# A change to a kernel

A Trainium2 kernel in Tile. Each change is traced through the code before it is run; then its result is given, and at the end why.

## The inputs

From the reference program:

~~~python
D_MODEL = 1024
BATCH = 1
SEQ = 2048
DEPTH = 1
HEAD_DIM = 64
A_Q_HEADS = 8
A_KV_HEADS = 2
A_WINDOW = 128
B_GROUPS = ((128, 1), (512, 4), (2048, 16))
B_HEADS_PER_GROUP = 8
A_WIDTH = A_Q_HEADS * HEAD_DIM
B_WIDTH = B_HEADS_PER_GROUP * HEAD_DIM
N_BRANCHES = 2
N_BUCKETS = 32
MAX_DISTANCE = 1024
REL_HEADS = A_Q_HEADS + len(B_GROUPS) * B_HEADS_PER_GROUP
PROJ_SIZES = (A_WIDTH, A_KV_HEADS * HEAD_DIM, A_KV_HEADS * HEAD_DIM,
              len(B_GROUPS) * B_WIDTH, len(B_GROUPS) * B_WIDTH, len(B_GROUPS) * B_WIDTH,
              A_WIDTH, B_WIDTH, N_BRANCHES * D_MODEL)
IN_WIDTH = sum(PROJ_SIZES)
EPS = 1e-6
NEG_INF = -1e30
kernel_name = "hybrid_gated_window_dilated_attention_block"
_drawn_inputs = setup_inputs
def setup_inputs(seed: int = 0) -> dict:
    key = jax.random.key(seed)
    ks = jax.random.split(key, 16)
    f32 = jnp.float32
    x = jax.random.normal(ks[0], (BATCH, SEQ, D_MODEL), f32)
    norm_gain = 1.0 + 0.02 * jax.random.normal(ks[1], (DEPTH, D_MODEL), f32)
    w_in = jax.random.normal(ks[2], (DEPTH, D_MODEL, IN_WIDTH), f32) * D_MODEL ** -0.5
    q_norm_a = 1.0 + 0.02 * jax.random.normal(ks[3], (DEPTH, HEAD_DIM), f32)
    k_norm_a = 1.0 + 0.02 * jax.random.normal(ks[4], (DEPTH, HEAD_DIM), f32)
    q_norm_b = 1.0 + 0.02 * jax.random.normal(ks[5], (DEPTH, HEAD_DIM), f32)
    k_norm_b = 1.0 + 0.02 * jax.random.normal(ks[6], (DEPTH, HEAD_DIM), f32)
    sink_a = 0.5 * jax.random.normal(ks[7], (DEPTH, A_Q_HEADS), f32)
    rel_bias = 0.5 * jax.random.normal(ks[8], (N_BUCKETS, REL_HEADS), f32)
    w_branch_a = jax.random.normal(ks[9], (DEPTH, A_WIDTH, D_MODEL), f32) * A_WIDTH ** -0.5
    w_branch_b = jax.random.normal(ks[10], (DEPTH, B_WIDTH, D_MODEL), f32) * B_WIDTH ** -0.5
    b_merge = 0.1 * jax.random.normal(ks[11], (DEPTH, N_BRANCHES, D_MODEL), f32)
    w_out = jax.random.normal(ks[12], (DEPTH, D_MODEL, D_MODEL), f32) * D_MODEL ** -0.5
    return {"x": x, "norm_gain": norm_gain, "w_in": w_in, "q_norm_a": q_norm_a,
            "k_norm_a": k_norm_a, "q_norm_b": q_norm_b, "k_norm_b": k_norm_b,
            "sink_a": sink_a, "rel_bias": rel_bias, "w_branch_a": w_branch_a,
            "w_branch_b": w_branch_b, "b_merge": b_merge, "w_out": w_out}
def setup_inputs(seed=0):
    import zlib
    import numpy as np
    out = dict(_drawn_inputs(seed))
    spreads = {}
    factors = {'norm_gain': 8.0,
     'q_norm_a': 8.0,
     'k_norm_a': 8.0,
     'q_norm_b': 8.0,
     'k_norm_b': 8.0,
     'sink_a': 8.0,
     'rel_bias': 3.027,
     'b_merge': 8.0}
    for name, (base, spread) in spreads.items():
        noise = np.random.default_rng([zlib.crc32(name.encode()), seed]).standard_normal(out[name].shape)
        drawn = base * np.exp(spread * noise) if base else spread * noise
        out[name] = jnp.asarray(drawn.astype(out[name].dtype))
    for name, factor in factors.items():
        out[name] = (out[name] * factor).astype(out[name].dtype)
    return out
~~~

## The kernel

This version passes the check below. Parts that the changes do not touch are left out, as marked.

~~~python
from contextlib import ExitStack
import heapq
import numpy as np
import concourse.bass as bass
import concourse.tile as tile
from concourse import mybir
from concourse.masks import make_identity
F32 = mybir.dt.float32
F16 = mybir.dt.float16
I32 = mybir.dt.int32
U16 = mybir.dt.uint16
BF16 = mybir.dt.bfloat16
AF = mybir.ActivationFunctionType
OP = mybir.AluOpType
AX = mybir.AxisListType
PSUM = bass.MemoryType.PSUM
DRAM = bass.MemoryType.DRAM
# ... lines 18 to 20 left out
NCH = D // 128
# ... lines 22 to 25 left out
PSC = 2.0 ** 14
VSC = 2.0 ** -20
SX = 2.0 ** 10
SE = S + 256
DCS = (3, 1, 5, 0, 4, 2, 7)
NG = 6
BCS = (0, 4, 1, 5, 2, 6, 3, 7)
def unit_order():
    us = [("A", 0, 0)]
    for p in range(4):
        us.append(("B", p, 1))
        if p == 0:
            us.append(("A", 1, 0))
        us.append(("B", p, 2))
        us.append(("B", p, 0))
    return us
UNITS = unit_order()
NU = len(UNITS)
NPAIR = 8 * NU
EVAC = (0.015, 0.025, 0.099)
NORM = (0.028, 0.136, 0.32, 0.626, 0.744, 0.904, 0.962, 1.033, 1.118)
LS = 2.887
LAGS = {'A': (-0.21, 0.002, 0.019, 0.144, 0.276, 0.337, 0.417), 'B': (-0.156, -0.001, 0.042, 0.169, 0.19, 0.379, 0.525)}
LV = {'A': 1.111, 'B': 1.829}
OUT = 0.007
B_LAST = 0.763
DRAIN = 0.8
A_MERGE = (0.085, 0.258, 0.51, 0.671, 1.503, 0.761)
B_MERGE = (-0.037, 0.133, 0.333, 0.507, 0.665, 1.053)
Y_PART = (-0.097, 0.483, 0.709, 0.893, 0.943)
Y_DMA = (-0.097, 0.45, 0.55, 1.05, 1.13, 1.2, 1.25)
Y_MAX_DMA = (0.026, 1.4, 1.45)
GATE = (-0.123, -0.064, 0.329)
W_STEP = (0.4, 0.465, 1.9, 0.445, 4.197, 0.146, 0.342)
W_MAX = (3.762, 3.892)
G_PREP = (5.907, 6.882, 7.102, 7.671, 7.712, 7.812, 7.942)
N_PREP = (6.3, 7.15, 7.753)
B_GAP = (0.4, 0.138, 0.231)
Y_FREE = 0.15
G_LATE = {6: 0.2, 9: 0.2, 7: 0.2}
Y_MAX = (0.026, 0.815, 0.839)
Y_MAX_A = (0.026, 1.9, 1.95)
X_LOAD = (15.23, 15.24, 18.98, 18.99, 23.61, 30.1, 23.62, 30.09, 30.58, 30.56, 30.55, 30.57, 33.96, 32.57, 32.55, 34.01)
X_SQ = (18.89, 18.9, 18.99, 19, 24.3, 30.11, 24.51, 30.24, 30.89, 30.62, 30.62, 30.62, 37.13, 44.55, 39.37, 40.39)
X_GROUPS = {(0,): (19.24, 19.72, False), (1,): (19.75, 19.76, False), (2, 3): (19.9, 20.54, False), (4, 5, 6, 7): (30.37, 30.48, False), (8, 9, 10, 11): (30.9, 33.71, False), (12, 13, 14, 15): (44.56, 44.57, False)}
X_PE = {0: (19.73, 'DVE', 19.74, 21.64, 21.65, 19.74, 19.88, 23.62), 1: (19.86, 'DVE', 19.87, 19.88, 21.57, 19.87, 20.18, 23.03), 2: (22.35, 'POOL', 24.76, 25.84, 26.01, 23.48, 25.57, 26.5), 3: (22.91, 'DVE', 23.58, 26.05, 27.83, 24.49, 26.48, 26.92), 4: (30.49, 'DVE', 32.46, 34.41, 34.42, 30.51, 31.01, 32.55), 5: (30.61, 'DVE', 33.39, 33.47, 38.01, 32.03, 32.32, 34.66), 6: (30.49, 'DVE', 34.23, 35.31, 36.43, 37.5, 37.74, 39.35), 7: (30.49, 'DVE', 30.88, 30.89, 31.06, 31.89, 32.12, 35.04), 10: (36.95, 'POOL', 41.96, 45.01, 49.86, 38.74, 45.56, 45.57), 13: (44.58, 'POOL', 50.78, 53.44, 61.29, 48.12, 64.82, 66.98)}
X_DMA = {8: (37.42, 37.43, 43.39, 43.4), 9: (36.06, 36.07, 39.46, 46.11), 11: (34.85, 36.01, 38.39, 38.4), 12: (45.91, 47.44, 48.36, 51.17), 14: (48.63, 56.1, 63.34, 63.35), 15: (46.56, 62.9, 60.99, 62.9)}
X_GN = 18.97
X_G = {0: [(18.9, 19.5), (18.98, 19.51), (18.99, 19.52), 20.36, 21.01, (22.18, 21.66), (24.66, 24.75)], 1: [(22.79, 23.6), (24.47, 23.69), (24.48, 24.31), 24.64, 24.67, (25.93, 25.62), (26.36, 26.13)], 2: [(34.02, 34.03), (37.02, 41.25), (44.25, 45.42), 47.43, 64.83, (67.54, 81.0), (67.55, 81.01)]}
X_W = {'ld': [32.56, 33.99, 33.97, 33.98], 'wg': [37.1, 37.13, 48.78, 36.57], 'ws': [47.23, 63.91, 63.05, 53.79], 'wsum': 66.92, 'wp': 67.32, 'wh': [71.31, 71.02, 67.33, 67.96], 'wl': [74.9, 77.74, 79.0, 70.09]}
X_BANK = {(0, 0): 's', (0, 1): 's', (1, 0): 's', (1, 1): 'pv', (2, 1): 'pv', (3, 0): 's', (3, 1): 'pv', (2, 0): 's', (4, 1): 's', (7, 0): 'pv', (7, 1): 'pv', (5, 1): 's', (4, 0): 's', (5, 0): 'pv', (6, 0): 's', (6, 1): 's', (10, 1): 's', (10, 0): 'pv', (13, 1): 's', (13, 0): 'pv'}
X_MM = ((24.96, 0, 0, (0,)), (26.37, 1, 0, (0,)), (28.74, 0, 0, (1,)), (34.42, 1, 0, (1,)), (40.35, 0, 1, (0, 1)), (40.36, 1, 1, (0, 1)), (53.58, 0, 2, (0, 1)), (63.4, 1, 2, (0, 1)), (73.93, 0, 3, (0, 1)), (74.84, 1, 3, (0, 1)))
X_EV = {(0, 0): (33.0, 34.18), (0, 1): (35.07, 38.26), (1, 0): (45.63, 45.64), (1, 1): (55.06, 62.89), (2, 0): (66.33, 66.34), (2, 1): (65.75, 65.76), (3, 0): (77.45, 77.47), (3, 1): (77.29, 86.83)}
X_WARM = ((6.01, 46), (19.8, 14), (20.47, 25))
# ... lines 80 to 93 stand in the diff
T_W = (0.3, 5.5, 1.1, 8.5, 0.9, 15.6, 16.1, 17.0, 0.9, 0.8)
T_B = (20.0, 6.5, 1.55, 0.8)
T_BR = (7.0, 0.95, 20.0, 9.0, 34.0)
T_A = (0.3, 0.2, 1.5, 0.8, 1.2)
T_M = (16.0, 14.0, 2.0, 2.0, 1.0)
T_OUT = (0.1, 0.1, 1.431, 2.0)
FILLS = ((2, None, (2, 2, 4, 5)), (3, 0, (8, 9, 10, 12)), (4, 1, (17, 18, 20, 21)), (5, 2, (24, 25, 26, 28)), (6, 4, (40, 41, 42, 44)), (9, 7, (64, 65, 66, 68)), (7, 10, (88, 89, 90, 92)), (8, 13, (116, 116, 118, 118)))
XT_BUFS = 14
RING = 576
KQ_COPY = 0.45
V_SLOTS = 12
PT_BUFS = 4
N_BIAS_A = 384
N_BIAS_B = 256
def block_kernel(tc, x, w_units, w_gate, w_mrg, w_brn, w_out, w_bra, gain, qkg, sink, bias_a, bias_b, b_merge, out):
    nc = tc.nc
    V = nc.vector
    A = nc.scalar
    G = nc.gpsimd
    T = nc.tensor
    es = ExitStack()
    cst = es.enter_context(tc.tile_pool(name="cst", bufs=1))
    xs = ExitStack()
    xp = xs.enter_context(tc.tile_pool(name="xp", bufs=1, side="right"))
    wp = es.enter_context(tc.tile_pool(name="wp", bufs=2))
    us = es.enter_context(tc.tile_pool(name="us", bufs=1))
    pj_p = es.enter_context(tc.tile_pool(name="pj", bufs=2, space=PSUM))
    main = ExitStack()
    sm = main.enter_context(tc.tile_pool(name="sm", bufs=2))
    ubuf = us.tile([128, 192], F32, name="ubuf")
    ucount = [0]
    def ucol():
        ucount[0] += 1
        return ubuf[:, ucount[0] - 1:ucount[0]]
    dr = es.enter_context(tc.tile_pool(name="dr", bufs=1, space=DRAM))
    done = set()
    idf = cst.tile([128, 128], F32, name="idf")
    make_identity(nc, idf[:])
    ones = cst.tile([128, 128], F32, name="ones")
    V.memset(ones[:], 1.0)
    XH = xp.tile([128, NCH, SE], F16, name="XH")
    XL = xp.tile([128, NCH, SE], F16, name="XL")
    gn = cst.tile([128, NCH], F32, name="gn")
    def pow2(mx, name):
        m = sm.tile([128, 1], F32, name="pw_m")
        V.tensor_scalar(m[:], mx, 2.0 ** -14, None, OP.max)
        p = sm.tile([128, 1], F32, name="pw_p")
        V.tensor_scalar(p[:].bitcast(I32), m[:].bitcast(I32), 0x7F800000, None, OP.bitwise_and)
        r = sm.tile([128, 1], F32, name="pw_r")
        V.reciprocal(r[:], p[:])
        s = ucol()
        inv = ucol()
        V.tensor_scalar(s[:], r[:], 2.0 ** 14, None, OP.mult)
        V.tensor_scalar(inv[:], p[:], 2.0 ** -14, None, OP.mult)
        return s, inv
    wtiles, wgs = {}, {}
    def raw_tile():
        return wp.tile([128, NCH, 384], F32, name="wraw", bufs=1)
    def w_load(u, parts=(0, 1, 2, 3)):
        if u not in wtiles:
            wtiles[u] = [raw_tile()]
# ... lines 155 to 188 left out
    def w_square(u, i):
        raw = wtiles[u][0]
        if len(wtiles[u]) == 1:
            wtiles[u] += [wp.tile([128, NCH, 384], F16, name="wh"), wp.tile([128, NCH, 384], F16, name="wl"),
# ... lines 193 to 221 left out
    def w_lo(u, i):
# ... lines 223 to 230 left out
        done.add(("w", u, i))
        if all(("w", u, k) in done for k in range(4)):
            done.add(("w", u))
# ... lines 234 to 269 left out
    zd = [dr.tile([2, S, 132], F32, name=f"zd{p}") for p in range(4)]
    ytd = [dr.tile([128, S], F32, name=f"ytd{c}") for c in range(8)]
    gtd = [dr.tile([128, S], F32, name=f"gtd{c}") for c in range(8)]
    mgd = {k: dr.tile([128, S], F32, name=f"mgd{k}") for k in range(16)}
    xsd = [dr.tile([128, 4, 4, 2, 512], F16, name=f"xsd{p}") for p in range(2)]
    sx = us.tile([128, 7, 2, 512], F16, name="sx")
# ... lines 276 to 284 left out
    def tproj(ps, wh, wl, c0, q, nch=NCH, XHt=XH, XLt=XL, ch0=0):
        for f in tproj_list(ps, wh, wl, c0, q, nch, XHt, XLt, ch0):
            f()
    def tproj_list(ps, wh, wl, c0, q, nch=NCH, XHt=XH, XLt=XL, ch0=0):
# ... lines 289 to 309 left out
    def g_square(c, i=None):
        if len(gw[c]) == 1:
            pool = gp if c > 1 else sp0
            bufs = 1 if c > 1 else 2
            gw[c] += [pool.tile([128, NCH, 128], F16, name="gh", bufs=bufs),
                      pool.tile([128, NCH, 128], F16, name="gl", bufs=bufs),
# ... lines 316 to 335 left out
    def g_lo(c, i=None):
# ... lines 337 to 339 left out
        done.add(("g", c, i))
        if i is None or all(("g", c, k) in done for k in range(2)):
            done.add(("g", c))
    def g_step(c, q):
        assert ("g", c) in done
# ... lines 345 to 348 left out
    def gate_steps(ps, c, q, ih, m):
# ... lines 350 to 360 left out
        def store():
            d = gtd[c] if m is None else mgd[m]
            nc.sync.dma_start(out=d[:, 512 * q:512 * q + 512], in_=th[0][:])
            done.add(("gt", c, q))
        return tanh, gate, store
    heap, seq = [], [0]
    def at(t, f, *args):
        seq[0] += 1
        heapq.heappush(heap, (t, seq[0], f, args))
# ... lines 370 to 374 left out
    def chain(steps):
        steps = sorted(steps, key=lambda e: e[0])
        done = [0]
        def go(k):
            if done[0] < k or steps[k][1](*steps[k][2:]) is False:
                at(now[0] + .04, go, k)
            else:
                done[0] = k + 1
        for k, e in enumerate(steps):
# ... lines 384 to 404 left out
    def x_square(t):
# ... lines 406 to 408 left out
        jk = sp0.tile([128, D], F16, name="jk")
# ... lines 410 to 421 left out
    def x_scale(t, engine):
        if engine == "ACT":
            A.activation(xts[t][:], xts[t][:], AF.Copy, scale=x_norm(t))
        elif engine == "POOL":
# ... lines 426 to 429 left out
    def x_hi_rows(t):
        xhs[t] = [sp0.tile([128, D], F16, name="xrow", bufs=4)[:], xts[t][:, :D // 2].bitcast(F16)]
# ... lines 432 to 434 left out
    def x_turn_rows(t, k):
        nc.sync.dma_start_transpose(out=(XH, XL)[k][:, :, 128 * t:128 * t + 128], in_=xhs[t][k])
        done.add(("x", t, k))
# ... lines 438 to 443 left out
    def x_hi(t, h):
        A.activation(XH[:, 4 * h:4 * h + 4, 128 * t:128 * t + 128], xps[t, h], AF.Copy)
    def x_lo(t, h):
        ts = slice(128 * t, 128 * t + 128)
        V.tensor_tensor(XL[:, 4 * h:4 * h + 4, ts], xps[t, h], XH[:, 4 * h:4 * h + 4, ts], OP.subtract)
        done.add(("x", t, h))
# ... lines 450 to 465 left out
    def warm(n):
        ps = pj_p.tile([128, 512], F32, name="pj")
        v = ones[:].bitcast(F16)
# ... lines 469 to 478 left out
    for t, (b, engine, *steps) in X_PE.items():
        at(b, x_scale, t, engine)
        for k, d in enumerate(steps):
# ... lines 482 to 487 left out
    for t in range(2):
        for k in range(2):
            at(X_END[0] + 1.2 * (2 * t + k), x_again, t, (XH, XL)[k])
# ... lines 491 to 507 left out
    for pos, c, q, halves in X_MM:
# ... lines 509 to 512 left out
        assert ("g", c) in done and all(("x", t, h) in done for i in halves for t in (4 * q + 2 * i, 4 * q + 2 * i + 1) for h in range(2))
        n = 256 * len(halves)
        o = 256 * halves[0]
        mm = [(ch, w, X) for ch in range(NCH) for w, X in ((0, XH), (0, XL), (1, XH))]
        for k, (ch, w, X) in enumerate(mm):
# ... lines 518 to 530 left out
    class Unit:
        def __init__(self, u):
            self.kind, self.idx, self.g = UNITS[u]
            self.u = u
            assert ("w", u) in done
# ... lines 536 to 545 left out
            self.v, self.kq, self.t, self.done = {}, {}, {}, {}
# ... lines 547 to 580 left out
    def subset(X, un, r, c):
        o = (128 * c or S // un.d) - 64 if un.shift else 128 * c
        return xclass((XH, XL)[X], un.g, r)[:, :, o:o + 128]
    ring = wk.tile([128, 6, 2 * RING], F16, name="kq", bufs=1)
    blocks = [0]
    vring = wk.tile([128, V_SLOTS, 2, 130], F16, name="vt", bufs=1)
    vfree = list(range(V_SLOTS))
    G.memset(vring[:, :, :, HD:HD + 1], 2.0 ** -14)
    class Pair:
# ... lines 590 to 593 left out
        def matmuls(self, i):
# ... lines 595 to 597 left out
            h, lo = subset(0, un, r, c), subset(1, un, r, c)
            for ch in range(NCH):
                for lhs, rhs in ((h, un.wh), (h, un.wl), (lo, un.wh)):
# ... lines 601 to 604 left out
        def plan(self, e):
# ... lines 606 to 608 left out
            steps = (self.square, self.stats, self.newton, self.scale, self.gain, self.hi, self.lo, self.swap, self.turn)
# ... lines 610 to 630 left out
        def square(self):
            n = 2 * self.nh * HD
            self.sp = wk.tile([128, 2, 6, 2, HD], F16, name="spl")
# ... lines 634 to 654 left out
        def hi(self):
# ... lines 656 to 658 left out
        def lo(self):
# ... lines 660 to 665 left out
        def turn(self):
            un = self.un
            for i, (r, c) in enumerate(self.subsets):
# ... lines 669 to 675 left out
        def edge(self, r, c, o):
# ... lines 677 to 680 left out
            elif un.n == 4:
                A.activation(ring[:, :, o + 512:o + 576], ring[:, :, o:o + 64], AF.Copy)
                un.kq[r, 4] = ring, o + 512
            else:
                first = wk.tile([128, 6, 64], F16, name="kq0", bufs=1)
# ... lines 686 to 689 left out
    class Item:
        def __init__(self, un, r, i, h0):
# ... lines 692 to 698 left out
            elif n == 1:
# ... lines 700 to 709 left out
        def plan(self, s):
            un = self.un
            steps = (self.room, self.logits, self.maxima, self.exps, self.hi, self.lo, self.turn)
# ... lines 713 to 770 left out
        def hi(self):
            n = 2 * len(self.segs)
            self.sp = wk.tile([128, 1536], F16, name="p2", bufs=3)[:, :256 * n]
            A.activation(self.sp[:, :128 * n], self.pr, AF.Copy, scale=PSC)
        def lo(self):
            n = 2 * len(self.segs)
            V.scalar_tensor_tensor(self.sp[:, 128 * n:], self.pr, PSC, self.sp[:, :128 * n], OP.mult, OP.subtract)
        def turn(self):
            n = 2 * len(self.segs)
            pt = wk.tile([128, 1536], F16, name="pt16", bufs=PT_BUFS)[:, :256 * n]
# ... lines 781 to 783 left out
        def values(self):
            un, n = self.un, len(self.segs)
            self.po = pv_p.tile([128, 2, 72], F32, name="pv")
            for j in range(2):
                vh = 0 if un.kind == "A" else j
                for k, (p, c0, w) in enumerate(((self.ph, 0, HD + 1), (self.ph, 66, HD), (self.pl, 0, HD + 1))):
                    for s, key in enumerate(self.segs):
# ... lines 791 to 796 left out
        def z_load(self):
            un, q = self.un, self.i // 2
            assert all(("z", un.idx, g, r, i) in done for g in (1, 2) for r in range(DIL[g]) for i in range(16 // DIL[g]))
# ... lines 800 to 804 left out
        def out(self, T0):
# ... lines 806 to 813 left out
            elif un.g == 0:
# ... lines 815 to 821 left out
        def z_store(self):
# ... lines 823 to 826 left out
            done.add(("z", un.idx, un.g, self.r, self.i))
    class YPart:
        def __init__(self, chunk, q, y):
            self.chunk, self.q, self.y = chunk, q, y
        def load(self):
            assert ("gt", self.chunk, self.q) in done
# ... lines 833 to 951 left out
    def window(u):
        v = raw_tile()[:].rearrange("p a b -> p (a b)")
# ... lines 954 to 969 left out
    def mg_step(q, k):
        ps = pj_p.tile([128, 512], F32, name="pj")
        assert ("w", NU) in done
# ... lines 973 to 979 left out
                      (t + W_STEP[2] + W_STEP[3] * i, w_square, u + 1, i),
                      (t + W_STEP[4] + W_STEP[3] * i, w_hi, u + 1, i),
                      (t + W_STEP[4] + W_STEP[5] + W_STEP[3] * i, w_lo, u + 1, i)]
        chain(steps + [(t + d, f, u + 1) for d, f in zip(W_MAX, (w_sum, w_pow))])
    for c, u, slots in FILLS:
        for q, k in enumerate(slots):
            fill.setdefault(k, []).append((g_step, c, q))
        if c == 2:
            continue
        t = 8 * u
        at(t + G_PREP[0] - .01, window, u)
        for i in range(2):
            at(t + G_PREP[0] + B_GAP[1] * i, lambda u=u, c=c, i=i: g_load(c, pre[u][0], (i,)))
        chain([(t + G_PREP[1] + .1 * i, g_gain, c, i) for i in range(2)]
              + [(t + d, f, c) for d, f in zip(G_PREP[2:6] + (G_PREP[6] + G_LATE.get(c, 0),), (g_square, g_sum, g_pow, g_hi, g_lo))])
    for k in range(8):
        u = 3 + k
        t = 8 * u
        if all(w != u for _, w, _ in FILLS):
            at(t + G_PREP[0] - .01, window, u)
        for j in range(4):
            at(t + N_PREP[0] + B_GAP[2] * j, piece_load, u, k, j)
        for half in range(2):
            at(t + N_PREP[1 + half], piece_square, u, k, half)
    chain([(98.0, piece_sum), (98.3, piece_pow)])
    for q in range(4):
        fill.setdefault(NPAIR + q, []).extend((mg_step, q, k) for k in range(2))
    def x_sums(ts, p, c):
        v1, v2, v3, v4 = (sx[:, i].rearrange("p a b -> p (a b)").bitcast(F32) for i in range(4))
        def whole(o, ch, tok):
            tok += 512 * p
            V.tensor_tensor(o, XH[:, ch, tok:tok + 512], XL[:, ch, tok:tok + 512], OP.add)
        def hi(v, i):
            A.activation(sx[:, 4 + i % 3, 0], v, AF.Copy, scale=X_SC[i])
        def lo(v, i):
            V.scalar_tensor_tensor(sx[:, 4 + i % 3, 1], v, X_SC[i], sx[:, 4 + i % 3, 0], OP.mult, OP.subtract)
            at(now[0] + X_SUM[1], store, i)
        def store(i):
            nc.sync.dma_start(out=xsd[p][:, i, c], in_=sx[:, 4 + i % 3])
            done.add(("xs", p, i, c))
        steps = ((whole, v1, c, 1024), (whole, v2, c + 4, 1024), (V.tensor_tensor, v2, v1, v2, OP.add), (hi, v2, 0),
                 (whole, v3, c, 0), (V.tensor_tensor, v1, v3, v1, OP.subtract), (lo, v2, 0), (hi, v1, 2),
                 (V.tensor_tensor, v3, v2, v3, OP.subtract), (hi, v3, 1), (whole, v4, c + 4, 0), (lo, v1, 2),
                 (V.tensor_tensor, v4, v4, v3, OP.subtract), (lo, v3, 1), (hi, v4, 3), (lo, v4, 3))
        for k, (f, *args) in enumerate(steps):
            at(ts[k], f, *args)
    def spread(n, parts):
        total = sum(b - a for a, b in parts)
        out = []
        for k in range(n):
            d = total * k / n
            for a, b in parts:
                if d < b - a:
                    out.append(a + d)
# ... lines 1034 to 1039 stand in the diff
    un, nxt = None, 0.0
    t = 0
    while t < NPAIR or heap or any(k >= t for k in fill):
        u, j = divmod(t, 8)
        steps = [(f, args) for f, *args in fill.pop(t, [])]
        if u < NU:
            if j == 0:
                un = Unit(u)
                at(t + .02, un.bias_load)
                at(t + .6, un.scales)
                at(t + .9, un.bias_scale)
            subs = [divmod(2 * j + i, un.n) for i in range(2)]
            pair = Pair(un, subs)
            e = [t + 3.9 / (7.8 + 5.2 * len(steps)), t + 7.8 / (7.8 + 5.2 * len(steps))]
            pair.plan(e)
            new = [(r, b) for r, c in subs for b in ([c - 1] if c else []) + ([c] if c == un.n - 1 else [])]
            items = [Item(un, r, b, h0) for r, b in new for h0 in ((0, 2) if un.kind == "A" else (0,))]
            for it in items:
                step = .25 if un.kind == "A" else .5
                nxt = max(nxt, t + LS)
                it.plan(nxt)
                nxt += step
            streams = [(e[0] - t, pair.matmuls, 0, None), (e[1] - e[0], pair.matmuls, 1, None)]
        else:
            streams = []
        streams += [(5.2 / (7.8 * (u < NU) + 5.2 * len(steps)), f, None, args) for f, args in steps]
        pos = t
        for share, f, i, args in streams:
            until(pos)
            if args is None:
                mm, after = f(i), ()
            else:
                mm, after = f(*args)
            for k, m in enumerate(mm):
                until(pos + share * k / len(mm))
                m()
            pos += share
            for k, a in enumerate(after):
                at(pos + GATE[k], a)
        until(t + .999)
        if t == NPAIR - 2:
            V.tensor_scalar(imh[:], wtiles[NU][2][:], 0.5 / SX, None, OP.mult)
        t += 1
    main.close()
    sm = es.enter_context(tc.tile_pool(name="sms", bufs=2))
    fin = ExitStack()
    ps_p = fin.enter_context(tc.tile_pool(name="fps", bufs=6, space=PSUM))
    taken = [0]
    def bank():
        taken[0] += 1
        return (pj_p if taken[0] % 8 in (0, 7) else ps_p).tile([128, 512], F32, name="pj" if taken[0] % 8 in (0, 7) else "fps")
    held[1] = False
    norm_bank[0] = bank
    wtp = fin.enter_context(tc.tile_pool(name="wt", bufs=1))
    wt = [wtp.tile([128, 7, 4, 512], F16, name=f"wt{k}") for k in range(2)]
    f1s = ExitStack()
    y0 = f1s.enter_context(tc.tile_pool(name="y0", bufs=1))
    yq = f1s.enter_context(tc.tile_pool(name="yq", bufs=4))
    f1 = ExitStack()
    fg = f1.enter_context(tc.tile_pool(name="f1", bufs=2))
    YS = {}
    (sa, ia), (sb, ib), (so, io) = (scales[k] for k in "abo")
    clock = [0.0]
    def job(us, mm):
        until(clock[0])
        for k, m in enumerate(mm):
            until(clock[0] + us * k / len(mm))
            m()
        clock[0] += us
        return clock[0]
    ygs, ypool = {}, [(fg, 2, "fg")]
    def y_load(c, q):
        ygs[c, q] = ypool[0][0].tile([128, 512], F32, name=ypool[0][2], bufs=ypool[0][1])[:]
        nc.sync.dma_start(out=ygs[c, q], in_=ytd[c][:, 512 * q:512 * q + 512])
    def y_hi(c, q):
        A.activation(YS[q][0][:, c, :], ygs[c, q], AF.Copy, scale=ys[c][:])
    def y_lo(c, q):
        V.scalar_tensor_tensor(YS[q][1][:, c, :], ygs[c, q], ys[c][:], YS[q][0][:, c, :], OP.mult, OP.subtract)
        done.add(("y", c, q))
    def y_part(t, q, ahead, early=None, loaded=0):
        for c in range(8):
            d = T_Y[7] if q == 2 else T_Y[8] if q == 3 else T_Y[2]
            b = t + d * c
            if c >= loaded:
                at(max(t - (T_Y[3] if early is None else early), b - ahead * d) + .001 * c, y_load, c, q)
            at(b, y_hi, c, q)
            at(b + T_Y[1], y_lo, c, q)
    rho, invb = [ucol() for _ in range(8)], []
    bnd, inv_m, rmx, i_o, so4 = (ucol() for _ in range(5))
    def tail_scales():
        def tt(*a):
            V.tensor_tensor(*(v[:] for v in a[:-1]), a[-1])
        V.tensor_scalar(so4[:], so[:], 0.25, None, OP.mult)
        for k, (s, inv) in enumerate(((sa, ia), (sb, ib))):
            mi, rm, iv = ucol(), ucol(), ucol()
            for c in range(3):
                tt(mi, mi if c else yi[4 * k], yi[4 * k + c + 1], OP.max)
                yield
            V.reciprocal(rm[:], mi[:])
            yield
            tt(rm, rm, s, OP.mult)
            tt(iv, mi, inv, OP.mult)
            yield
            for c in range(4 * k, 4 * k + 4):
                tt(rho[c], rm, yi[c], OP.mult)
            invb.append(iv)
        tt(bnd, invb[0], invb[1], OP.add)
        tt(inv_m, invb[0], invb[1], OP.max)
        yield
        V.tensor_scalar(bnd[:], bnd[:], 2.0 ** 31, None, OP.mult)
        V.reciprocal(rmx[:], inv_m[:])
        yield
        s_m, i_m = pow2(bnd[:], "m")
        for c in range(8):
            V.tensor_scalar(rho[c][:], rho[c][:], invb[c // 4][:], rmx[:], OP.mult, OP.mult)
        V.tensor_scalar(inv_m[:], inv_m[:], s_m[:], 0.125, OP.mult, OP.mult)
        V.tensor_scalar(i_o[:], i_m[:], io[:], 16.0, OP.mult, OP.mult)
    def run(steps):
        if next(steps, run) is not run:
            at(now[0] + T_R[1], run, steps)
# ... lines 1160 to 1174 stand in the diff
        bw["out", j] = rv
    def b_blocks(t0, j):
# ... lines 1177 to 1187 stand in the diff
        nc.sync.dma_start(out=raw[:, :, :n], in_=w_brn[i][:, :, 384 - n:])
        bw[i] = [raw[:, :, :n]]
        if i:
            br_tiles(i)
    def br_tiles(i):
        n = 384 if i < 2 else 256
        bw[i] += [wp.tile([128, NCH, n], F16, name=k) if i < 2 else f2b.tile([128, NCH, n], F16, name=k, bufs=1)
                                   for k in ("wh", "wl")]
    def br_split(i, c):
        raw, wh, wl = bw[i]
        A.activation(wh[:, c, :], raw[:, c, :], AF.Copy, scale=rho[c][:])
        V.scalar_tensor_tensor(wl[:, c, :], raw[:, c, :], rho[c][:], wh[:, c, :], OP.mult, OP.subtract)
        if c == 7:
            done.add(("br", i))
    def br_prep(t, i):
        at(t, br_load, i)
        for c in range(8):
            at(t + T_BR[0] + T_BR[1] * c, br_split, i, c)
    ims = {}
    def prep(t, u):
        sq = [(t + T_W[0], w_load, u), (t + T_W[5], w_sum, u), (t + T_W[6], w_pow, u)]
        for i in range(4):
            sq += [(t + T_W[1] + T_W[2] * i, w_gain, u, i), (t + T_W[3] + T_W[4] * i, w_square, u, i),
                   (t + T_W[7] + T_W[8] * i, w_hi, u, i), (t + T_W[7] + T_W[8] * i + T_W[9], w_lo, u, i)]
        chain(sq)
    sidx = {S1: 0, S2: 1, S3: 2, S4: 3}
# ... lines 1214 to 1220 stand in the diff
            return [sx[:, m - 2 if i else 6, k, :] for k in range(2)]
# ... lines 1222 to 1234 stand in the diff
        o = 512 * p + (1024 if b == A22 else 0)
        return [X[:, c + (0 if b == A11 else 4), o:o + 512] for X in (XH, XL)]
    tw = {}
    def w_sums(t, n):
        u = NU + 1 + n
        def begin():
            raw, s, inv, wh, wl = wtiles[u]
            q4, q16 = ucol(), ucol()
            V.tensor_scalar(q4[:], s[:], 0.25, None, OP.mult)
            V.tensor_scalar(q16[:], s[:], 0.0625, None, OP.mult)
            if n < 4:
                t2 = [yq.tile([128, 512], F32, name="yq")[:].bitcast(F16).rearrange("p (b c d) -> p b c d", b=2, c=4) for _ in range(2)]
            else:
                o = S + 128 * (n - 4)
                t2 = [X[:, :, o:o + 128].rearrange("p (b c) d -> p b c d", b=2) for X in (XH, XL)]
            b11, b12, b21, b22 = (raw[:, 4 * i:4 * i + 4, 128 * j:128 * j + 128] for i in range(2) for j in range(2))
            o1, o3, o2, o4 = b11, b12, b22, b21
            for k, (b, o, x, y) in enumerate(((T1, o1, b12, b11), (T3, o3, b22, b12), (T2, o2, b22, o1), (N4, o4, b21, o2))):
                h, l = ([w[:, 4 * k:4 * k + 4, 256:384] for w in (wh, wl)] if k < 2 else [t2[i][:, k - 2] for i in range(2)])
                tw[n, b] = h, l
                q = q16 if b == N4 else q4
                def low(h=h, l=l, o=o, b=b, q=q):
                    V.scalar_tensor_tensor(l, o, q[:], h, OP.mult, OP.subtract)
                    done.add(("tw", n, b))
                at(now[0] + T_S[3] * k, lambda o=o, x=x, y=y: V.tensor_tensor(o, x, y, OP.subtract))
                at(now[0] + T_S[3] * k + T_S[4], lambda h=h, o=o, q=q: A.activation(h, o, AF.Copy, scale=q[:]))
                at(now[0] + T_S[3] * k + T_S[5], low)
        at(t, begin)
    def gate_group(n, p):
        dc, u = DCS[n + 1], NU + 1 + n
        raw, s, inv, wh, wl = wtiles[u]
        if n not in ims:
            ims[n] = ucol(), ucol()
            for k in range(2):
                V.tensor_scalar(ims[n][k][:], inv[:], (8.0 if k else 0.5) / SX, None, OP.mult)
        def tile_(z):
            return fg.tile([128, 512], F32, name="f" + z)[:]
        def weight(bl, ch):
            if bl in (T1, T2, T3, N4):
                assert ("tw", n, bl) in done, (n, bl)
                return [w[:, ch, :] for w in tw[n, bl]]
            assert ("w", u) in done
            i, j = {B11: (0, 0), B21: (4, 0), B22: (4, 1)}[bl]
            return [w[:, i + ch, 128 * j:128 * j + 128] for w in (wh, wl)]
        def products(ps, x, bl, first):
            mm = []
            for ch in range(4):
                for k, w in ((0, 0), (1, 0), (0, 1)):
                    i = len(mm)
                    mm.append(lambda ch=ch, k=k, w=w, i=i: T.matmul(
                        ps[:], lhsT=weight(bl, ch)[w], rhs=xblock(x, ch, p)[k], start=(first and i == 0), stop=(i == 11), skip_group_check=not first))
            return mm
        def gate(o, v, k, q, late, first=False):
            at(now[0] + late, lambda: A.activation(o, v, AF.Tanh, bias=bmh[:, 8 * k + dc:8 * k + dc + 1], scale=ims[n][0 if first else 1][:]))
            at(now[0] + late + T_S[6], lambda: nc.sync.dma_start(out=mgd[2 * dc + k][:, 512 * (q + p):512 * (q + p) + 512], in_=o))
        v = {}
        def one(ps):
            v["a"] = tile_("a")
            A.activation(v["a"], ps[:], AF.Copy, scale=0.0625)
        def two(ps):
            gate(tile_("d"), ps[:], 0, 0, 0, True)
        def plus(o, w, ps):
            if o not in v:
                v[o] = tile_(o)
            V.tensor_tensor(v[o], ps[:], v[w], OP.add)
        def done_(o, w, k, q):
            def f(ps):
                plus(o, w, ps)
                gate(v[o], v[o], k, q, T_S[8])
            return f
        banks = {}
        steps = [("x", A11, B11, one), ("y", S2, T2, lambda ps: plus("c", "a", ps)), ("x", A12, B21, two),
                 ("y", S3, T3, lambda ps: plus("d", "a", ps)), ("z", S1, T1, done_("d", "d", 1, 2)),
                 ("y", A22, N4, done_("a", "a", 0, 2)), ("z", S4, B22, done_("c", "c", 1, 0))]
        if n == 0:
            steps[1:3] = steps[2:0:-1]
        for z, x, bl, f in steps:
            first = z not in banks
            if first:
                banks[z] = bank()
            ps = banks[z]
# ... lines 1316 to 1325 stand in the diff
        if n:
            prep(t + b, NU + 1 + n)
    for j, b, d in T_O:
        at(t + b, b_load, j)
        at(t + d, b_blocks, t + d, j)
    at(t + T_G[0], br_load, 0)
    at(t + T_G[1] - .1, br_tiles, 0)
    for c in range(8):
        at(t + T_G[1] + .95 * c, br_split, 0, c)
    def y_ahead(c):
        ygs[c, 2] = yq.tile([128, 512], F32, name="yq")[:]
        nc.sync.dma_start(out=ygs[c, 2], in_=ytd[c][:, 1024:1536])
    for c in range(4):
        at(t + T_H[0] + T_H[1] * c, y_ahead, c)
    def y_tiles():
        YS[0] = [y0.tile([128, 8, 512], F16, name=f"Y0{k}") for k in range(2)]
    at(t + T_G[2], y_tiles)
    y_part(t + T_G[3], 0, 2, 0.9)
    for n in range(NG):
        for _ in zip(gate_group(n, 0), gate_group(n, 1)):
            pass
    until(clock[0] + T_GATE[0] + T_S[8] + T_S[6] + .05)
    f1.close()
    xs.close()
    f2b = f1s.enter_context(tc.tile_pool(name="f2b", bufs=2))
    rs = ExitStack()
    f2 = rs.enter_context(tc.tile_pool(name="f2", bufs=2, side="right"))
    yp = rs.enter_context(tc.tile_pool(name="yp", bufs=1, side="right"))
    rs2 = ExitStack()
    yp2 = rs2.enter_context(tc.tile_pool(name="yp2", bufs=1, side="right"))
    yp3 = rs2.enter_context(tc.tile_pool(name="yp3", bufs=1, side="right"))
    ypool[0] = yp3, 5, "yg"
    for q, pool in ((1, yp), (2, yp2)):
        YS[q] = [pool.tile([128, 8, 512], F16, name=f"Y{q}{k}") for k in range(2)]
    gates, kept = {}, {}
    def a_blocks(t0, ch, qp):
        a11, a21, a12, a22 = kept[ch, qp], kept[ch, qp + 2], kept[ch + 4, qp], kept[ch + 4, qp + 2]
        t = f2.tile([128, 512], F32, name="ms", bufs=1)[:]
        def store(mm, b):
            nc.sync.dma_start(out=mtd[qp][:, :, b, ch].rearrange("g p k t -> p g (k t)"),
                              in_=mm[:].rearrange("p g k t -> p g (k t)"))
            done.add(("m", qp, ch, b))
        def put(b, v):
            mm = f2.tile([128, 4, 2, 128], F16, name="mm", bufs=4)
            hi, lo = split(mm[:, :, 0, :], mm[:, :, 1, :], v.rearrange("p (g t) -> p g t", g=4), inv_m)
            hi()
            yield
            lo()
            at(now[0] + T_A[4], store, mm, b)
            yield
        V.tensor_tensor(t, a21, a22, OP.add)
        after = {1: (a21, a11, a21, OP.subtract), 2: (t, t, a11, OP.subtract), 4: (a12, a12, t, OP.subtract)}
        for i, (b, v) in enumerate(((A11, a11), (S1, t), (A22, a22), (A12, a12), (S3, a21), (S2, t), (S4, a12))):
            b0 = t0 + T_A[1] + T_A[2] * i
            def begin(i=i, b=b, v=v, b0=b0):
                p = put(b, v)
                next(p)
                at(b0 + T_A[3], next, p)
                if i in after:
                    o, x, y, op = after[i]
                    at(b0 + T_A[3] + .05, lambda: V.tensor_tensor(o, x, y, op))
            at(b0, begin)
    def m_load(pool, g, bufs):
        assert all(("m", g // 4, ch, b) in done for ch in range(4) for b in range(7))
        ms[g] = pool.tile([128, 7, 4, 2, 128], F16, name="M", bufs=bufs)
        nc.sync.dma_start(out=ms[g][:], in_=mtd[g // 4][g % 4])
    def gate_load(dc, q):
        for k in range(2):
            gates[dc, q, k] = g = (f2.tile([128, 512], F32, name="kp", bufs=9) if k == 0 else
                                   f2b.tile([128, 512], F32, name="fg1", bufs=3))
            nc.sync.dma_start(out=g[:], in_=mgd[2 * dc + k][:, 512 * q:512 * q + 512])
    def branch_pair(i, dc, q):
        set_, col = (i // 3, i % 3) if i < 6 else (2, i - 6)
        assert ("br", set_) in done and all(("y", c, q) in done for c in range(8))
        for k in range(2):
            ps = bank()
            def product(ps=ps, k=k):
                g = gates[dc, q, k]
                V.scalar_tensor_tensor(g[:], g[:], 1.0, ps[:], OP.add, OP.mult)
            e = job(2.6, tproj_list(ps, *bw[set_][1:3], 128 * col, 0, 4, YS[q][0], YS[q][1], 4 * k))
            at(e + T_GATE[1], product)
        def merge():
            m = gates[dc, q, 0]
            G.tensor_tensor(m[:], m[:], gates[dc, q, 1][:], OP.add)
            kept[dc, q] = m[:]
        at(e + T_GATE[2], merge)
        return e
    steps = [(0, 0), (1, 0), (2, 0), (0, 2), (1, 2), (3, 0), (2, 2), (3, 2)] + [(i, q) for p in (4, 6) for q in (0, 2) for i in (p, p + 1)]
    steps += [(i, q) for p in (0, 4) for q in (1, 3) for i in range(p, p + 4)]
    t = clock[0]
    for k in range(3):
        at(t + T_H[2] + T_Y[9] * k, gate_load, BCS[steps[k][0]], steps[k][1])
# ... lines 1418 to 1425 stand in the diff
        e = branch_pair(i, BCS[i], q)
        if k + 3 < len(steps):
            at(e + T_GATE[3], gate_load, BCS[steps[k + 3][0]], steps[k + 3][1])
        p = (i // 2, q % 2)
        left[p] = left.get(p, 0) + 1
        if left[p] == 4:
            at(e + T_GATE[2] + T_A[0], lambda t0=e + T_GATE[2] + T_A[0], ch=BCS[i] % 4, qp=q % 2: a_blocks(t0, ch, qp))
        if k == 11:
            ypool[0] = yq, 4, "yq"
            for c in range(4):
                at(clock[0] + T_Y[10] + .5 * c, y_load, c, 3)
        if k == 13:
            YS[3] = [y0.tile([128, 8, 512], F16, name=f"Y0{j}") for j in range(2)]
            y_part(clock[0] + T_Y[6], 3, 4, loaded=4)
        if k == 15:
            until(clock[0])
            rs2.close()
            mp_ = rs.enter_context(tc.tile_pool(name="mp", bufs=1, side="right"))
            for g in range(2):
                at(clock[0] + T_M[0] + T_M[1] * g, m_load, mp_, g, 2)
    until(clock[0] + T_GATE[2] + .05)
    f1s.close()
    f3 = fin.enter_context(tc.tile_pool(name="f3", bufs=2))
    xr = {}
    def x_load2(g):
        for i in range(2):
            for h in range(2):
                xr[g, i, h] = f3.tile([128, 512], F32, name=f"xr{i}{h}")
                nc.sync.dma_start(out=xr[g, i, h][:], in_=x[128 * g + 1024 * i:128 * g + 1024 * i + 128,
                                                            512 * h:512 * h + 512])
    def product_list(ps, a, b, m, cols=slice(0, 512)):
        mm = []
        for ch in range(4):
            for k, w in ((0, 0), (0, 1), (1, 0)):
                i = len(mm)
                mm.append(lambda ch=ch, k=k, w=w, i=i: T.matmul(
                    ps[:, :cols.stop - cols.start], lhsT=m[:, a, ch, k, :], rhs=wt[w][:, b, ch, cols], start=(i == 0), stop=(i == 11)))
        return mm
    def group(g):
        assert all(("b", j, b) in done for j in range(4) for b in range(7))
        x11, x12, x21, x22 = (xr[g, i, h] for i in range(2) for h in range(2))
        p1, u2 = (wp.tile([128, 512], F32, name=k) for k in ("wh", "wl"))
        p5, u3 = (f3.tile([128, 512], F32, name=f"pr{i}", bufs=1) for i in range(2))
        def copy(p, ps):
            A.activation(p[:], ps[:], AF.Copy, scale=i_o[:])
        def plus(o, ps, v):
            V.scalar_tensor_tensor(o[:], ps[:], i_o[:], v[:], OP.mult, OP.add)
        def add(o, v):
            G.tensor_tensor(o[:], o[:], v[:], OP.add)
        def store(i, h):
            nc.sync.dma_start(out=out[128 * g + 1024 * i:128 * g + 1024 * i + 128, 512 * h:512 * h + 512],
                              in_=xr[g, i, h][:])
        later = ((A11, B11, lambda ps: (copy(p1, ps), add(x11, p1))),
# ... lines 1479 to 1566 left out
~~~

## The check

Each version is built for the chip and then run in the instruction-level simulator with its race detector on. The run must end, and the outputs must be finite and agree with the reference within bounds. A version can fail by a data race, a semaphore race, a deadlock, NaN or inf, wrong values, a read of memory that it has not written, or a refusal by the build. The simulator fills memory that was never written with NaN and refuses most reads of bytes that still belong to an earlier tile. Tile gives a tile its slot at its first write; tiles of one tag take their slots in the order in which the code first writes them, while other ready work may be reordered; a deadlock over slots is found when the kernel is built. The race detector takes semaphore waits and drains, with what follows from them, as order. Queue order serves between TensorE's matmuls and transposes, except in the row-tile case below; on another engine it does not order a compute instruction's write after an earlier compute instruction's read, whatever the distance. It also counts as data races, when nothing orders them, two engines on one PSUM bank and 32-partition quadrant, reads included; two matmuls from different row tiles of one tiling mode into one bank and quadrant; and two Pool instructions in which different Q7 cores both read or both write the same 16 partitions, the cores being counted from each operand's start partition. A wait on an engine's compute instruction covers its earlier compute instructions. Most reads of SBUF or PSUM bytes last written under another tensor's name are refused, padding included.

## Change 1, to the kernel above

~~~diff
--- before.py
+++ after.py
@@ -80,14 +80,14 @@
 X_END = (68.1, 71.1, 75.1)
 X_TH = 1.2
 X_SC = (0.25, 0.25, 0.25, 0.0625)
-X_SUM = ((5, 16), (19, 33), (44, 59), (68, 83), (93, 104)), 0.2
+X_SUM = ((3, 14.5), (19, 33), (48, 60.5), (71.5, 84.5), (97, 108)), 0.35, 109.0
 T_Y = (2.0, 0.8, 1.6, 1.5, 4.0, 26.0, 0.5, 1.3, 2.1, 1.6, 2.0)
 T_P = ((0, 0.0, 0.03), (1, 7.0, 31.0), (2, 37.5, 60.5), (3, 69.4, 92.4), (4, 105.8, 128.8), (5, 142.2, 165.2))
-T_O = ((0, 60.0, 68.0), (1, 95.0, 103.0), (2, 196.0, 204.0))
-T_OB = (58.0, 66.0)
+T_O = ((2, 38.0, 48.0), (3, 68.0, 80.0), (0, 104.0, 116.0), (1, 140.0, 152.0))
+T_OB = ((2, 40.0), (3, 50.0))
 T_G = (173.0, 183.0, 193.0, 194.5)
 T_R = (60.0, 1.2)
-T_X = ((1, 0.0), (2, 2.0), (0, 14.0), (3, 22.0))
+T_X = ((1, 1, 0.0), (2, 0, 0.02), (2, 1, 0.04), (0, 0, 0.06), (0, 1, 4.0), (3, 0, 14.0), (3, 1, 15.0))
 T_S = (2.0, 11.0, 0.85, 1.6, 0.75, 1.5, 0.9, 1.3, 0.8)
 T_H = (176.0, 2.0, 0.02)
 T_GATE = (0.1, 0.1, 0.9, 1.0, 1.0)
@@ -1034,6 +1034,11 @@
                     break
                 d -= b - a
         return out
+    def xs_early():
+        for o, p, i, c, n in ((0, 0, 1, 0, 4), (4, 1, 2, 2, 2), (6, 1, 0, 3, 1)):
+            assert all(("xs", p, i, c + k) in done for k in range(n))
+            nc.sync.dma_start(out=sx[:, o:o + n], in_=xsd[p][:, i, c:c + n])
+    at(X_SUM[2], xs_early)
     times = spread(128, X_SUM[0])
     for k in range(8):
         x_sums(times[16 * k:16 * k + 16], k // 4, k % 4)
@@ -1160,15 +1165,13 @@
     A11, A12, A22, S1, S2, S3, S4 = range(7)
     B11, B21, B22, T1, T2, T3, N4 = range(7)
     mtd = [dr.tile([4, 128, 7, 4, 2, 128], F16, name=f"mtd{k}") for k in range(2)]
+    wod = [dr.tile([128, 2, 7, 512], F16, name=f"wod{k}") for k in range(2)]
     bw, ms = {}, {}
     def split(hi, lo, v, scale):
         return (lambda: A.activation(hi, v, AF.Copy, scale=scale[:]),
                 lambda: V.scalar_tensor_tensor(lo, v, scale[:], hi, OP.mult, OP.subtract))
     def b_load(j):
-        if j < 3:
-            rv = sx[:, :4].rearrange("p a b c -> p a (b c)").bitcast(F32)
-        else:
-            rv = raw_tile()[:].rearrange("p a b -> p (a b)")[:, :2048].rearrange("p (a b) -> p a b", b=512)
+        rv = rawb[:]
         for i in range(2):
             for h in range(2):
                 nc.sync.dma_start(out=rv[:, 2 * i + h, :], in_=w_out[h, :, 4 * i + j, :])
@@ -1177,11 +1180,17 @@
         b11, b12, b21, b22 = (bw["out", j][:, k, :] for k in range(4))
         sub = {0: (b11, b12, b11), 1: (b12, b22, b12), 3: (b22, b22, b11), 5: (b21, b21, b22)}
         for i, (b, v) in enumerate(((B11, b11), (B22, b22), (B21, b21), (T1, b11), (T3, b12), (T2, b22), (N4, b21))):
-            hi, lo = split(wt[0][:, b, j, :], wt[1][:, b, j, :], v, so4)
+            hi, lo = split(wt[0][:, b, j % 2, :], wt[1][:, b, j % 2, :], v, so4)
             at(t0 + T_B[2] * i, hi)
             at(t0 + T_B[2] * i + T_B[3], lambda lo=lo, b=b: (lo(), done.add(("b", j, b))))
             if i in sub:
                 at(t0 + T_B[2] * i + T_B[3] + .05, lambda o=sub[i]: V.tensor_tensor(*o, OP.subtract))
+        if j > 1:
+            for k in range(2):
+                at(t0 + T_B[2] * 6 + T_B[3] + 2 + .1 * k, lambda k=k: nc.sync.dma_start(out=wod[j - 2][:, k], in_=wt[k][:, :, j - 2, :]))
+    def b_back(j):
+        for k in range(2):
+            nc.sync.dma_start(out=wt[k][:, :, j, :], in_=wod[j - 2][:, k])
     def br_load(i):
         raw = raw_tile()
         n = 384 if i < 2 else 256
@@ -1214,7 +1223,7 @@
     def xsum(p, i, c):
         m = 4 * p + c
         if i == 1:
-            return [s2[p][:, k, c, :] for k in range(2)]
+            return [sx[:, c, k, :] if p == 0 else s2[:, k, c, :] for k in range(2)]
         if i == 3:
             return [X[:, c, 1024 + 512 * p:1536 + 512 * p] for X in (XH, XL)]
         if i == 2 and m > 5 or i == 0 and m > 6:
@@ -1222,13 +1231,15 @@
         return [wt[k][:, m, 2 if i else 3, :] for k in range(2)]
     def xs_load(p, i):
         assert all(("xs", p, i, c) in done for c in range(4))
-        if i == 1:
-            for k in range(2):
-                nc.sync.dma_start(out=s2[p][:, k], in_=xsd[p][:, i, :, k])
-            return
-        for c in range(4):
-            for k, v in enumerate(xsum(p, i, c)):
-                nc.sync.dma_start(out=v, in_=xsd[p][:, i, c, k])
+        n = 4 if p == 0 or i == 3 else 2 if i == 2 else 3
+        for k in range(2):
+            if i == 1:
+                v = s2[:, k]
+            elif i == 3:
+                v = (XH, XL)[k][:, :4, 1024 + 512 * p:1536 + 512 * p]
+            else:
+                v = wt[k][:, 4 * p:4 * p + n, 2 if i else 3, :]
+            nc.sync.dma_start(out=v, in_=xsd[p][:, i, :n if i != 1 else 4, k])
     def xblock(b, c, p):
         if b in sidx:
             return xsum(p, sidx[b], c)
@@ -1316,10 +1327,10 @@
             at(job(2.6, products(ps, x, bl, first)) + T_GATE[0], f, ps)
             yield
     t = t0 = clock[0]
-    s2 = [y0.tile([128, 2, 4, 512], F16, name=f"Y0{p}") for p in range(2)]
-    for i, d in T_X:
-        for p in range(2):
-            at(t + d + .01 * p, xs_load, p, i)
+    rawb = y0.tile([128, 4, 512], F32, name="Y00")
+    s2 = y0.tile([128, 2, 4, 512], F16, name="Y01")
+    for i, p, d in T_X:
+        at(t + d, xs_load, p, i)
     at(t + T_R[0], run, tail_scales())
     for n, b, d in T_P:
         w_sums(t + d, n)
@@ -1418,8 +1429,8 @@
     y_part(t + T_Y[4], 2, 6, T_Y[4] - .01, 4)
     br_prep(t + T_BR[3], 1)
     br_prep(t + T_BR[4], 2)
-    at(t + T_OB[0], b_load, 3)
-    at(t + T_OB[1], b_blocks, t + T_OB[1], 3)
+    for j, d in T_OB:
+        at(t + d, b_back, j)
     y_part(t + T_Y[5], 1, 5)
     left = {}
     for k, (i, q) in enumerate(steps):
~~~

### Trace

1. Hunks in the diff's order.
   - Constants: `X_SUM` gets new spans, a store lag of 0.35 and a third entry 109.0. `T_O` becomes (2, 38, 48), (3, 68, 80), (0, 104, 116), (1, 140, 152). `T_OB` becomes a list of (j, time). `T_X` gains a half index. `T_R` stays as a context line, `(60.0, 1.2)`.
   - `xs_early`: three DMAs from `xsd` into `sx` slots 0-3, 4-5 and 6.
   - New DRAM tiles `wod0` and `wod1`, [128, 2, 7, 512] F16; `b_load` now always reads into `rawb`.
   - `b_blocks` writes `wt[k][:, b, j % 2, :]`, and for j > 1 stores that slot to `wod`; `b_back` reloads it to slot j.
   - `xsum`/`xs_load`: S2 of half 0 comes from `sx`, S2 of half 1 from the single `s2`; the loads are merged per k.
   - `rawb` takes tag `Y00`, `s2` takes tag `Y01`, both in `y0`.
   - The final `b_load`/`b_blocks` of j = 3 become `b_back` for j = 2 and 3.

2. `X_SUM`. The spans total 11.5 + 14 + 12.5 + 13 + 11 = 62, over 128 steps, so 0.484 apart. The last step stands at 108 - 0.484 = 107.52 and its `store` at about 107.87. `xs_early` at 109.0 follows it, and NPAIR = 8 * 14 = 112, so it runs in the main loop. Its assertions on `("xs", p, i, c + k)` hold by then.

3. `xs_early` shapes. `sx[:, 0:4]` is [128, 4, 2, 512] and `xsd[0][:, 1, 0:4]` is the same. The other pairs have n = 2 and n = 1. Does the mapping agree with `xsum`? For i = 2 and m = 6, 7 it reads `sx[:, m - 2]`, slots 4 and 5, which hold half 1, c = 2, 3. For i = 0 and m = 7 it reads slot 6, half 1, c = 3. For i = 1 and p = 0 it reads `sx[:, c, k]`. All agree. The slots were scratch and staging of `x_sums`, whose instructions are all issued earlier on the same tile; Tile orders the overwrite after those readers.

4. `xs_load` counts. Half 0 takes n = 4 for i = 0 and 2 (m = 0 to 3). Half 1 takes n = 2 for i = 2 (m = 4, 5) and n = 3 for i = 0 (m = 4 to 6). The remaining m lie in `sx`. Destination `wt[k][:, 4 * p:4 * p + n, 2 or 3, :]` is [128, n, 512], as is `xsd[p][:, i, :n, k]`. The highest m is 6, inside the 7 of `wt`. For i = 3 the target is `(XH, XL)[k][:, :4, 1024 + 512 * p:...]`, the place `xsum` reads. No mismatch.

5. Loads before uses. Jobs are 2.6 long, two halves alternating. In group 0 the second and third steps are swapped, so S2 starts at 10.4 (half 1 loaded at 0.0), S3 at 15.6 (loaded at 0.02 and 0.04), S1 at 20.8 (0.06 and 4.0), S4 at 31.2 (14 and 15). Each load is issued first.

6. `y0` tags. `rawb` is 4 * 512 * 4 = 8192 B; the old `Y00` tile was 2 * 4 * 512 * 2 = 8192 B, as is each `YS[0]` tile. No growth. Is `rawb` finished before `y_tiles` at 193? The last blocks run from 152 to 152 + 9.3 + 0.8 = 162.1. Is `s2` finished? The last S2 job is group 5 (start 182), second step, half 1, ending at 192.4 at the latest; the first write of the new tile comes after 194.5. No slot is held by a later reader.

7. Slots 0 and 1 of `wt`. j = 2 writes slot 0 from 48 to 58.1 and is stored at 60.1 and 60.2; j = 0 overwrites slot 0 from 116. j = 3 writes slot 1 from 80 to 90.1, stored at 92.1; j = 1 overwrites it from 152. The DMA waits are Tile's, both sides being tracked tiles. Slots 2 and 3 hold S3 and S1 until the gates end, and `b_back` is issued 40 and 50 after that, inside the 32 branch pairs of 5.2. The shapes [128, 7, 512] match on both sides.

8. Loads into `rawb`: 38, 68, 104, 140, against block ends 58.1, 90.1, 126.1, 162.1. Each next load is issued after the earlier block's last read.

9. The scale operand of `b_blocks`: `split(wt[0][:, b, j % 2, :], wt[1][:, b, j % 2, :], v, so4)`, where hi is `A.activation(hi, v, AF.Copy, scale=scale[:])`. Who writes `so4`? It is one of `(ucol() for _ in range(5))`, a fresh column of `ubuf`, handed out once. The printed writer is the first statement of work in `tail_scales`: `V.tensor_scalar(so4[:], so[:], 0.25, None, OP.mult)`. That is a generator, so calling it at `at(t + T_R[0], run, tail_scales())` executes nothing; its body first runs at t + 60.

10. Are both times on one base? `t = t0 = clock[0]` precedes both the `T_R` line and the `for j, b, d in T_O` loop, and `T_O` is used as `at(t + d, b_blocks, t + d, j)`. Before, the earliest d was 68, after 60. Now the first is 48. For j = 2, hi runs at 48, 49.55, 51.1, ..., 57.3 and lo from 48.8 to 58.1. All seven blocks are issued before the write at 60.

11. Could Tile move the write forward? Dependencies come from the order in which the code issues accesses: a read issued first followed by a write is a write-after-read, which keeps the write later. So ScalarE and VectorE take a [128, 1] pointer scalar from a column that nothing has written. The Trainium skill on ScalarE says that scale may be such a per-partition pointer and multiplies every input, so no element escapes it. `ubuf` is allocated at the start, with each column given out once, so no older value stands there; the fill is NaN.

12. The consequence would be NaN in `wt` slot 0, then in `wod[0]`, then in slot 2, then in every output product of ch = 2. Blocks j = 3, 0 and 1 start at 80 or later and read a written scale.

13. Weighing: the sx, wt, wod and Y00/Y01 moves close. The `so4` read at 48 ahead of its write at 60 occurs on every schedule, and it is met first as a read of a never-written column, with NaN as what follows. The forecast is a failure by reading unwritten memory.

Verdict before the run: it reads memory that it has not written, or goes out of bounds (chance of passing: 4 in 100).

### Result

The version read memory that it had not written, or went out of bounds.

~~~text
RuntimeError: Attempt to read data for sbuf tensor ubuf_73 (id: 6) accessed memory that's uninitialized
~~~

## Trying a fix

Steps 9 to 12 found this fault: the uninitialized `ubuf_73` is the tile whose column `so4` is read at t + 48, before its write at t + 60. A repair must issue the write first; hoisting it out of `tail_scales` leaves `T_O` and the other scales' times alone.

~~~diff
--- before.py
+++ after.py
@@ -1135,5 +1135,4 @@
         def tt(*a):
             V.tensor_tensor(*(v[:] for v in a[:-1]), a[-1])
-        V.tensor_scalar(so4[:], so[:], 0.25, None, OP.mult)
         for k, (s, inv) in enumerate(((sa, ia), (sb, ib))):
             mi, rm, iv = ucol(), ucol(), ucol()
@@ -1332,4 +1331,5 @@
     for i, p, d in T_X:
         at(t + d, xs_load, p, i)
+    V.tensor_scalar(so4[:], so[:], 0.25, None, OP.mult)
     at(t + T_R[0], run, tail_scales())
     for n, b, d in T_P:
~~~

The write of `so4` is now issued at t itself, before every call of `b_blocks`, so Tile makes the reads from t + 48 on wait for it. It needs `so`, which is unpacked from `scales` earlier and is likely written in the main loop, in left-out lines. No column or tile is added. The remaining risk is a second fault in the moves of `sx`, `wt` or `Y00` that this one hid; the trace found none, so passing is likely. Chance of passing: 88 in 100.

The patched version passed the check.

The run confirms that issuing the write of `so4` ahead of the blocks is enough for the check; the patched version was not run on a chip. The patch cures the fault and gives up no part of the change. The forecast's place for the write of `so` is a guess at left-out lines; the pass shows only that `so` was written in time. A `T_R[0]` below 48 would also put this write first, but it would move the other tail scales, and it was not tried.

## Why change 1 failed

The deciding rule, from the order in which the code issues accesses and from the message, is that a read issued before its producer gets no dependency on that producer. Before the change the earliest blocks stood at 68, after the generator's start, and that alone protected these lines.

A chip would be harmed too: the Trainium skill has ACTIVATE multiply each input by the scale, so stale bytes would scale all seven j = 2 blocks.

The trace in hindsight. Steps 9 to 11 decided it, and they hold. The result settles the column's state: step 11's claim that nothing had written it rested on printed lines only, with others left out, and the message, together with the repair that passed, bears it out. The NaN chain of step 12 was not run, since the simulator stopped at the read. The trace named no second fault, and the patched version keeps the `sx`, `wt`, `wod` and `rawb` moves of steps 3 to 8.

To carry over. When a schedule constant moves a consumer earlier, compare its new issue time with the issue time of the write of every operand it reads, scalars included, and also of those written inside a generator whose body starts only at its first scheduled step.
